# Multi-layer network of gated FFNs and mixers with split-precision streamed weights

A Trainium2 kernel in Tile, and a series of changes to it. Each change is traced through the code, then its result is given.

Weights are streamed by DMA from one packed array into raw tiles. Each unit that is not an ada unit is split into a high and a low F32R part, kept in `wh`/`wl` slots or in borrowed pairs recorded in `self.own`. `take` prepares the next units in plan order, matmuls accumulate them in PSUM, and `release` moves `self.pos` on and prepares further units. Evacuations are generators kept in `self.late`, while longer side work sits in `self.bg` and `self.side` and is advanced between matmuls. Tile orders reads and writes from the access history and hands out slots per tag, so a reused tag such as A to F waits for the last reader of its earlier tile.

## The inputs

The reference program's inputs, by name, type and shape:

~~~text
x: float32 [1, 256, 1024]
c: float32 [1, 1024]
w_ada: float32 [1, 1024, 9216]
b_ada: float32 [1, 9216]
g_ffn1: float32 [1, 1024]
w1_gate: float32 [1, 1024, 2816]
w1_up: float32 [1, 1024, 2816]
w1_down: float32 [1, 2816, 1024]
g_mix: float32 [1, 1024]
w_in: float32 [1, 1024, 7248]
g_q_lat: float32 [1, 768]
w_uq: float32 [1, 768, 1536]
g_kv_lat: float32 [1, 256]
w_ukv: float32 [1, 256, 2048]
w_conv: float32 [1, 4, 3072]
a_log: float32 [1, 8]
dt_bias: float32 [1, 8]
g_gdn_out: float32 [1, 128]
w_o_mla: float32 [1, 1024, 1024]
w_o_gdn: float32 [1, 1024, 1024]
w_out: float32 [1, 1024, 1024]
g_ffn2: float32 [1, 1024]
w2_gate: float32 [1, 1024, 2816]
w2_up: float32 [1, 1024, 2816]
w2_down: float32 [1, 2816, 1024]
g_final: float32 [1024]
p_2: float32 [2, 1, 256, 256]
ffn1_norm_2: float32 [2, 1024]
ffn1_wg_2: float32 [2, 1024, 2816]
ffn1_wu_2: float32 [2, 1024, 2816]
ffn1_wd_2: float32 [2, 2816, 1024]
mix_norm_2: float32 [2, 1024]
w_in_2: float32 [2, 1024, 10272]
sc_conv_w_2: float32 [2, 3, 1024]
sc_w_out_2: float32 [2, 1024, 1024]
m_conv_w_2: float32 [2, 4, 3072]
m_conv_b_2: float32 [2, 3072]
m_dt_bias_2: float32 [2, 32]
m_A_log_2: float32 [2, 32]
m_D_2: float32 [2, 32]
m_norm_2: float32 [2, 2048]
m_w_out_2: float32 [2, 2048, 1024]
w_o_2: float32 [2, 1024, 1024]
ffn2_norm_2: float32 [2, 1024]
ffn2_wg_2: float32 [2, 1024, 2816]
ffn2_wu_2: float32 [2, 1024, 2816]
ffn2_wd_2: float32 [2, 2816, 1024]
ple_norm_2: float32 [2, 1024]
ple_w_gate_2: float32 [2, 1024, 1024]
ple_w_proj_2: float32 [2, 256, 1024]
final_norm_2: float32 [1024]
~~~

## The kernel

This version passes the check below. Parts that the changes do not touch are left out, as marked.

~~~python
from collections import deque
from contextlib import ExitStack
import numpy as np
import concourse.bass as bass
import concourse.tile as tile
from concourse import mybir
F32 = mybir.dt.float32
F32R = mybir.dt.float32r
AF = mybir.ActivationFunctionType
ALU = mybir.AluOpType
AX = mybir.AxisListType
D = 1024
S = 256
KD = D // 128
FF = 2816
KF = FF // 128
EPS = 1e-6
HB = 4
RB = 3
GROUP = 2048
SLACK = 400
LEAD = 4
BY_PE = 2
KEEP = (9, 12, 20)
LOW = (4, 4)
SIDE = 4
BACK = 8
EARLY = 22
MID = (40, 24)
AT = (36, 16)
class Unit:
    def __init__(self, name, src, layer, k0, kc, cols, ada=None, turned=True):
        self.name, self.src, self.layer, self.k0, self.kc, self.cols = name, src, layer, k0, kc, cols
        self.n = len(cols)
        self.size = kc * self.n
        self.ada, self.turned = ada, turned
# ... lines 37 to 51 left out
def dense(name, src, layer, kc, cols):
    out = []
    for c in range(len(cols) // 128):
        for k0 in range(0, kc, 8):
            out.append(Unit(name, src, layer, k0, min(8, kc - k0), cols[c * 128:c * 128 + 128]))
    return out
# ... lines 58 to 64 left out
class Pool:
    def __init__(self, net, pool, bufs):
        self.net, self.pool, self.bufs, self.given = net, pool, bufs, {}
    def tile(self, shape, dtype, tag=None, bufs=None, name=None):
        kw = {} if tag is None else {"tag": tag}
        if bufs is not None:
            kw["bufs"] = bufs
        t = self.pool.tile(shape, dtype, name=name, **kw)
        given = self.given.setdefault(tag or name, [])
        n = bufs or self.bufs
        if len(given) >= n:
            old = self.net.mem.get(given[-n], {})
            self.net.mem[t.name] = {None: (max((max(v[0:2]) for k, v in old.items() if k != "read"), default=0.0), 0.0, None)}
        given.append(t.name)
        return t
class Engine:
    TABLE = {"Exp": 1, "Sqrt": 2, "Silu": 3, "Sigmoid": 4, "Ln": 5}
# ... lines 82 to 131 left out
class Net:
    def __init__(self, ctx, tc, plan, par, aps):
# ... lines 134 to 140 left out
        pool = lambda name, bufs, **kw: Pool(self, ctx.enter_context(tc.tile_pool(name=name, bufs=bufs, **kw)), bufs)
# ... lines 142 to 199 left out
    def touch(self, v, end, write, key):
# ... lines 201 to 203 left out
        for c in r:
            w, rd, by = m.get(c, (0.0, 0.0, key))
            m[c] = (end, rd, key) if write else (w, max(rd, end), by)
    def col(self, key, i=0, p=128):
        c = self.par_at[key] + i
        return self.par[0:p, c:c + 1]
    def mul2(self, out, a, b):
        self.V.tensor_tensor(out=out, in0=a, in1=b, op=ALU.mult)
    def add2(self, out, a, b):
        self.V.tensor_tensor(out=out, in0=a, in1=b, op=ALU.add)
    def stt(self, out, a, s, b, op0=ALU.mult, op1=ALU.add):
        self.V.scalar_tensor_tensor(out=out, in0=a, scalar=s, in1=b, op0=op0, op1=op1)
    def act_(self, out, in_, f, **kw):
        self.S.activation(out, in_, f, **kw)
    def split(self, h, l, x):
        self.act_(h, x, AF.Copy)
        self.V.tensor_tensor(out=l, in0=x, in1=h, op=ALU.subtract)
# ... lines 221 to 223 left out
    def load(self, upto=10 ** 9):
        while self.n_dma < min(upto, len(self.groups)):
            off, size, _ = self.groups[self.n_dma]
            if self.extra and self.n_dma % (RB + 1) == RB:
                if self.last_extra is not None and self.left[self.last_extra]:
                    return
                t = self.act.tile([128, GROUP], F32, tag="X", name="raw")
                self.last_extra = self.n_dma
            else:
                if len(self.pooled) >= RB and self.left[self.pooled[-RB]]:
                    return
                t = self.raws.tile([128, GROUP], F32, tag="raw", name="raw")
                self.pooled.append(self.n_dma)
            self.nc.sync.dma_start(
                out=t[:, 0:size],
                in_=self.aps["wpack"][off:off + 128 * size].rearrange("(p f) -> p f", p=128),
            )
            self.dma = max(self.dma, self.written(t[:, 0:size], "dma", True)) + 1.421 * size
            self.touch(t[:, 0:size], self.dma + 1500, True, "dma")
            self.raw[self.n_dma] = t
            self.n_dma += 1
    def hi(self):
# ... lines 246 to 250 left out
        if u.ada is None:
            if i not in self.own and self.lent:
                self.own[i] = self.lent.pop(0)
            h = self.own[i][0] if i in self.own else self.wp.tile([128, 1024], F32R, tag="wh", name="wh")
# ... lines 255 to 259 left out
    def lo(self):
# ... lines 261 to 264 left out
        if u.ada is None:
            l = self.own[i][1] if i in self.own else self.wp.tile([128, 1024], F32R, tag="wl", name="wl")
# ... lines 267 to 281 left out
    def step(self):
# ... lines 283 to 290 left out
        self.evolve()
    def upto(self, i):
        while self.n_lo <= i:
            if self.n_hi == self.n_lo:
                self.hi()
            self.lo()
    def until(self, limit):
        self.limit = limit
        self.ahead(0)
        self.upto(limit - 1)
    def ahead(self, least=1, most=1000):
        for _ in range(least):
            self.step()
        while self.can_hi() and most:
            self.step()
            most -= 1
    def take(self, name, n=1):
        out = []
        for r in range(self.pos, self.pos + n):
            i = self.order[r]
            assert self.plan[i].name == name, (self.plan[i].name, name)
            self.upto(i)
            out.append((i, self.plan[i], *self.ready[i]))
        return out
    def lend(self, tags):
        self.ahead_of = HB + 2 * len(tags)
        if self.lending:
            return
        self.lending = tags
        for tag in tags:
            t = self.act.tile([128, 4, 1024], F32R, tag=tag, name="lent")
            self.lent += [(t[:, j], t[:, j + 1], tag) for j in (0, 2)]
    def back(self):
        self.lent, self.lending, self.ahead_of = [], (), HB
    def clear(self, tag):
        assert tag not in [own[2] for own in self.own.values()], tag
    def release(self, units):
        for i, *_ in units:
            del self.ready[i]
            own = self.own.pop(i, None)
            if own and own[2] in self.lending:
                self.lent.append(own)
        self.pos += len(units)
        self.ahead(len(units), 1 if self.lending else 1000)
    def pump(self, force=False):
        for g in self.bg[:self.width]:
            if force or self.t["pe"] + SLACK >= self.when.get(g, 0) + 260:
                self.front = 0.0
                if next(g, StopIteration) is StopIteration:
                    self.bg.remove(g)
                    self.when.pop(g, None)
                else:
                    self.when[g] = self.front
    def spawn(self, g, first=False):
        self.bg.insert(0 if first else len(self.bg), g)
        self.when[g] = max(self.t["act"], self.t["dve"])
    def drain(self):
        while self.bg:
            self.pump(True)
    def defer(self, gen):
        while len(self.late) >= 3:
            for _ in self.late.pop(0):
                pass
        self.late.append(gen)
# ... lines 355 to 358 left out
    def aside(self):
        if self.side and next(self.side[0], StopIteration) is StopIteration:
            self.side.pop(0)
    def flush(self):
        while self.late:
            self.evolve()
        while self.side:
            self.aside()
    def mm3(self, ps, wh, wl, x, start, stop):
# ... lines 368 to 370 left out
        self.T.matmul(ps, wl, xh, start=False, stop=stop, skip_group_check=True)
    def blocks(self, units, j=0):
        out, k = [], 0
        for _, u, h, l in units:
# ... lines 375 to 377 left out
    def products(self, jobs, mov, a=0, b=None):
        K = len(mov)
        for ps, blk, first in jobs:
            for k in range(a, K if b is None else b):
                self.mm3(ps, *blk[k], mov[k], start=(k == 0 and first), stop=(k == K - 1))
                if k % 2:
                    self.pump()
    def dense(self, name, n, mov, evac, late=0, per=1, tail=1):
        c, K, N = 0, len(mov), mov[0][0].shape[-1]
        if late:
            units = self.take(name, late)
            pss = [self.pm.tile([128, 512], F32, tag="mm", name="mm")[:, 0:N] for _ in range(late)]
            for a, b in ((0, K - tail), (K - tail, K)):
                for i in range(late):
                    for k, w in list(enumerate(self.blocks(units[i:i + 1])))[a:b]:
                        self.mm3(pss[i], *w, mov[k], start=k == 0, stop=k == K - 1)
                    if a:
                        self.pump()
                        self.defer(evac(i, pss[i]))
                        self.release(units[i:i + 1])
            c = late
        while c < n:
            ps = self.pm.tile([128, 512], F32, tag="mm", name="mm")[:, 0:N]
            k = 0
            for i in range(per):
                units = self.take(name, 1)
                blk = self.blocks(units)
                for j, w in enumerate(blk):
                    self.mm3(ps, *w, mov[k], start=k == 0, stop=k == K - 1)
                    k += 1
                    if j % 2:
                        self.pump()
                self.pump()
                if i == per - 1:
                    self.defer(evac(c, ps))
                self.release(units)
            c += 1
    def init_state(self):
        a = self.act
        self.x = a.tile([128, KD, S], F32, tag="x", name="x")
        self.xhb = a.tile([128, KD, S + 2], F32R, tag="xh", name="xh")
        self.xlb = a.tile([128, KD, S + 2], F32R, tag="xl", name="xl")
# ... lines 420 to 422 left out
        self.ones = self.const.tile([128, 128], F32, name="ones")
        self.eps = self.const.tile([128, 1], F32, name="eps")
        self.par = self.const.tile([128, self.aps["par"].shape[1]], F32, name="par")
        self.V.memset(self.ones, 1.0)
        self.V.memset(self.eps, EPS)
        self.eps2 = self.const.tile([128, 2], F32, name="eps2")
        self.V.memset(self.eps2[:, 0:1], 128.0 * EPS * EPS)
        self.V.memset(self.eps2[:, 1:2], EPS * EPS)
    def square_in(self, c, x):
        if c == 0:
            self.acc = self.tmp.tile([128, S], F32, tag="acc", name="acc")
            self.act_(self.acc, x, AF.Square)
        else:
            sq = self.tmp.tile([128, S], F32, tag="sq", name="sq")
# ... lines 437 to 439 left out
    def rstd(self, dim, out=None, bias=None):
        ps = self.pb.tile([128, 512], F32, tag="bg", name="rs")
        self.T.matmul(ps[:, 0:S], self.ones, self.acc, start=True, stop=True)
        r = self.tmp.tile([128, S], F32, tag="rt", bufs=1, name="rt")
        self.act_(r, ps[:, 0:S], AF.Sqrt, scale=1.0 / dim, bias=self.eps[:, 0:1] if bias is None else bias)
        R = self.tmp.tile([128, S], F32, tag="R", name="R") if out is None else out
        self.V.reciprocal(R, r)
        return R
    def chunks16(self, dtype):
        t = [self.act.tile([128, 8, S], dtype, tag=k, name="ch") for k in "EF"]
        return [t[c // 8][:, c % 8] for c in range(16)]
# ... lines 451 to 475 left out
    def ffn(self, name, scale, then, R=False, biased=False, lead=1, feed=None):
        H = []
        def places():
            if not H:
                hh, hl = [self.act.tile([128, 16, S], F32R, tag=k, name="h" + k) for k in "AB"]
                H.extend((hh[:, c], hl[:, c]) for c in range(16))
            else:
                hm = self.act.tile([128, 12, S], F32R, tag="D" if R else "C", name="hm")
                H.extend((hm[:, c], hm[:, 6 + c]) for c in range(KF - 16))
        def evac(c, ps):
            if biased:
                t = self.tmp.tile([128, 2, S], F32, tag="gu4", name="gu")
                b = [self.bias(p) for p in ps]
                for j in range(2):
                    self.times_R(t[:, j], ps[j][:, 0:S])
                gate, up = t[:, 0], t[:, 1]
            elif R:
                t = self.tmp.tile([128, 2, S], F32, tag="gu4", name="gu")
                self.mul2(t, ps, self.need("R")[:, None, :].to_broadcast([128, 2, S]))
                gate, up = t[:, 0], t[:, 1]
            else:
                gate, up = ps[:, 0], ps[:, 1]
            yield
            sg = self.tmp.tile([128, S], F32, tag="sg", bufs=3, name="sg")
            self.act_(sg, gate, AF.Silu, **({"bias": b[0][:, 0:1]} if biased else {}))
            yield
            hf = self.tmp.tile([128, S], F32, tag="hf", bufs=3, name="hf")
            if biased:
                self.stt(hf, up, b[1][:, 0:1], sg, ALU.add, ALU.mult)
            else:
                self.mul2(hf, sg, up)
            self.act_(H[c][0], hf, AF.Copy)
            yield
            self.V.tensor_tensor(out=H[c][1], in0=hf, in1=H[c][0], op=ALU.subtract)
        def pair(c, u):
            if biased:
                ps = [self.pm.tile([128, 512], F32, tag="mm", name="mm")[:, 0:S + 2] for _ in range(2)]
                return ps, [(ps[j], self.blocks(u[j:j + 1]), True) for j in range(2)]
            ps = self.pm.tile([128, 2, S], F32, tag="mm", name="mm")
            return ps, [(ps[:, j], self.blocks(u[j:j + 1]), j == 0) for j in range(2)]
        mov = self.movb if biased else self.mov
        K = len(mov)
        us = self.take(name + "_gu", 2 * lead)
        us = [us[2 * c:2 * c + 2] for c in range(lead)]
        made = [pair(c, us[c]) for c in range(lead)]
        for k in range(K):
            if feed:
# ... lines 523 to 526 left out
        if lead > 1:
            self.ahead_of = HB
        if R:
            self.lend("C")
        for c in range(lead):
            self.pump()
            self.defer(evac(c, made[c][0]))
            self.release(us[c])
        for c in range(lead, KF):
            if feed and c in KEEP:
                (lambda: self.keep(0), lambda: self.keep(1), self.consts)[KEEP.index(c)]()
            if c == 14:
# ... lines 539 to 555 left out
    def taps(self, t, dst, w, n, m, j0, bias=None, rest=1, copy=False):
        a = self.tmp.tile([128, S], F32, tag="hf", bufs=3, name="cva")
# ... lines 558 to 562 left out
        if copy:
            u = self.tmp.tile([128, S], F32, tag="sg", bufs=3, name="cvu")
# ... lines 565 to 568 left out
        for i in range(n - 2, -1, -1):
            sh = n - 1 - i
            self.stt(a[:, sh:S], t[:, 0:S - sh], self.col(w, i * m + j0), a[:, sh:S])
        yield
        dst(a)
    def softplus_rows(self, out, x):
        T = lambda n: self.tmp.tile([128, S], F32, tag=n, bufs={"sg": 3, "hf": 3, "rt": 1}.get(n, 2), name="sp" + n)
        e, u, c, r = T("sg"), T("hf"), T("sq"), T("rt")
        self.act_(e, x, AF.Abs)
        yield
        self.act_(e, e, AF.Exp, scale=-1.0)
        yield
        self.V.tensor_scalar(u, e, 1.0, None, ALU.add)
        self.stt(c, u, -1.0, e, ALU.add, ALU.subtract)
        self.V.tensor_scalar(r, e, -0.5, 1.0, ALU.mult, ALU.add)
        self.mul2(c, c, r)
        self.act_(out, u, AF.Ln)
        yield
        self.V.tensor_tensor(out=out, in0=out, in1=c, op=ALU.subtract)
        self.stt(out, x, 0.0, out, ALU.max, ALU.add)
    def mixer2(self, l, then):
        n = "m%d" % l
        nc, V, T = self.nc, self.V, self.T
        nm = self.act.tile([128, 16, S], F32R, tag="D", name="nm")
        bc = self.chunks16(F32)
        xs = self.act.tile([128, 16, S], F32, tag="A", name="xs")
        cT = self.one.tile([128, 6, 32], F32, tag="cT", name="cT")
        st = self.one.tile([128, S], F32R, tag="st", name="st")
        mov = [(nm[:, k], nm[:, 8 + k]) for k in range(KD)]
        sc = lambda k: (self.xh[:, k], self.xl[:, k])
        def normed():
            ys = [xs[:, 8 + c] for c in range(KD)]
            for c in range(KD + 2):
                if c > 1:
                    self.stt(nm[:, 6 + c], ys[c - 2], self.col("mix_norm_2%d" % l, c - 2), nm[:, c - 2], ALU.mult, ALU.subtract)
                if c < KD:
                    y = ys[c]
                    self.mul2(y, self.x[:, c], self.need("R"))
                    self.act_(nm[:, c], y, AF.Copy, scale=self.col("mix_norm_2%d" % l, c))
                yield
        def evac_ga(c, ps):
# ... lines 610 to 612 left out
            if c == 1:
                self.side.append(normed())
        def evac_dt(c, ps):
            t = self.tmp.tile([128, S], F32, tag="acc", name="dt")
            self.times_R(t, ps)
            V.tensor_scalar(t, t, self.col(n + "dtb"), None, ALU.add)
            yield
            dt = self.one.tile([128, S], F32, tag="dt", name="dt")
            na = self.one.tile([128, 1], F32, tag="na", name="na")
            self.act_(na, self.col(n + "al"), AF.Exp)
            yield from self.softplus_rows(dt, t)
            V.tensor_scalar(na, na, -1.0, None, ALU.mult)
            ac = self.one.tile([128, S], F32, tag="ac", name="ac")
            V.tensor_scalar(ac, dt, na[:, 0:1], None, ALU.mult)
            for i in range(2):
                V.tensor_tensor_scan(ac[:, i * 128:i * 128 + 128], self.ones, ac[:, i * 128:i * 128 + 128],
                                     initial=0.0, op0=ALU.mult, op1=ALU.add)
            self.side.append(sums(dt, ac))
        def sums(dt, ac):
            for _ in range(SIDE):
                yield
            dl = self.tmp.tile([128, S], F32, tag="sq", name="dl")
            V.tensor_scalar(dl[:, 0:128], ac[:, 0:128], ac[:, 127:128], None, ALU.subtract)
            self.spawn(columns(dt, ac, dl))
            yield
            hf = self.tmp.tile([128, S], F32R, tag="hf", bufs=3, name="hf")
            V.tensor_copy(hf, ac)
            V.tensor_copy(st, ac)
            V.tensor_tensor(out=st[32:64], in0=ac[32:64], in1=hf[32:64], op=ALU.subtract)
        def columns(dt, ac, dl):
            ps = self.pb.tile([128, 512], F32, tag="bg", name="cols")
            for i, t in enumerate((ac[:, 0:128], ac[:, 128:256], dt[:, 0:128], dt[:, 128:256], dl[:, 0:128])):
                T.transpose(ps[:, i * 32:i * 32 + 32], t[0:32], self.ident[0:32, 0:32])
            ea = self.one.tile([128, 32], F32, tag="ea", name="ea")
            self.act_(cT[:, 0:5], ps[:, 0:160].rearrange("p (a b) -> p a b", b=32), AF.Copy)
            self.act_(cT[:, 4], ps[:, 128:160], AF.Exp, scale=-1.0)
            self.act_(cT[:, 5], ps[:, 32:64], AF.Exp)
            return
            yield
        def evac_conv(dst, j0):
            return lambda c, ps: self.taps(ps, lambda a: self.act_(dst(c), a, AF.Silu), n + "cw", 4, 24, j0 + c, self.col(n + "cb", j0 + c), 3, True)
        k = lambda i: kb[:, i]
        hv = lambda t: t.rearrange("p (h e) -> p h e", e=64)
        I = lambda t, i: t[:, i * 128:i * 128 + 128]
        def head(g, X, Y):
# ... lines 658 to 669 left out
            bt = self.bt = self.tmp.tile([128, 128], F32, tag="bt", bufs=1, name="bt")
            self.act_(bt, I(Y[0], 2), AF.Copy)
            cm = self.tmp.tile([128, 2, 128], F32, tag="cm", bufs=1, name="cm")
# ... lines 673 to 728 left out
        def ssd():
            b = [self.pb.tile([128, 512], F32, tag="bg", name="ssd") for _ in range(4)]
            last = iter(())
            for g in range(4):
                X, Y = (b[0:2], b[2:4]) if g % 2 == 0 else (b[2:4], b[0:2])
# ... lines 734 to 741 left out
        def post(g):
# ... lines 743 to 746 left out
            sq = self.tmp.tile([128, 4, S], F32, tag="gu4", name="sq4")
# ... lines 748 to 752 left out
            ps = self.pm.tile([128, 512], F32, tag="mm", name="rs")
# ... lines 754 to 759 left out
        def post_split(g):
            for c in range(4 * g, 4 * g + 4):
                self.act_(yh[:, c], zz[:, c], AF.Copy, scale=self.col(n + "mn", c))
                yield
                self.stt(yl[:, c], zz[:, c], self.col(n + "mn", c), yh[:, c], ALU.mult, ALU.subtract)
# ... lines 765 to 767 left out
        def evac_cxb(c, ps):
            i = c // 3
            if c % 3 == 0:
                self.cx = self.tmp.tile([128, S], F32, tag="acc", name="cx")
# ... lines 772 to 780 left out
            else:
                t = self.tmp.tile([128, S], F32, tag="sg", bufs=3, name="sb")
# ... lines 783 to 793 left out
        def evac_mo(c, ps):
            t = self.tmp.tile([128, S], F32, tag="sg", bufs=3, name="mg")
# ... lines 796 to 799 left out
            yield
            V.tensor_tensor(out=mg[:, 8 + c], in0=t, in1=mg[:, c], op=ALU.subtract)
        def evac_o(c, ps):
            self.add2(self.x[:, c], self.x[:, c], ps)
# ... lines 804 to 806 left out
        self.dense(n + "_dt", 1, self.mov, evac_dt)
        while self.side:
            self.aside()
        self.ahead_of = LOW[1]
# ... lines 811 to 820 left out
        zz = self.act.tile([128, 16, S], F32, tag="B", name="zz")
        kb = self.act.tile([128, 8, 512], F32, tag="C", name="ssd")
        self.spawn(ssd())
        self.dense(n + "_z", 16, mov, evac_z)
        self.dense(n + "_cxb", 24, mov, evac_cxb)
        self.flush()
        self.dense(n + "_so", 8, [sc(k) for k in range(8)], evac_so, late=3)
        self.drain()
        yh = self.act.tile([128, 16, S], F32R, tag="A", name="yh")
        yl = self.act.tile([128, 16, S], F32R, tag="C", name="yl")
        for g in range(4):
            self.spawn(post_split(g))
        self.dense(n + "_gm", 8, mov, evac_gm)
        self.flush()
        self.drain()
        self.width = 1
        mg = self.act.tile([128, 16, S], F32R, tag="D", name="mg")
# ... lines 838 to 841 left out
    def consts(self):
        c = self.aps["const"]
        self.ct = self.const.tile([128, 416], F32, name="ct")
        self.nc.sync.dma_start(out=self.ct, in_=c[:, 0:416])
        self.k1 = self.table(416)
        self.nc.sync.dma_start(out=self.par[:, 105:], in_=self.aps["par"][:, 105:])
# ... lines 848 to 850 left out
    def table(self, a):
        t = self.one.tile([128, 896], F32, tag="k1", name="k1")
        self.nc.sync.dma_start(out=t, in_=self.aps["const"][:, a:a + 896])
        return t
    def ada_piece(self, u, src):
# ... lines 856 to 864 left out
    def c_row(self):
        t = self.act.tile([128, 16, S], F32, tag="D", name="crow")
# ... lines 867 to 888 left out
    def need(self, name):
        while getattr(self, name) is None:
            self.pump(True)
        return getattr(self, name)
# ... lines 893 to 896 left out
        def then(c):
            if c == KD - 2:
                sh = self.ada(shift)[:, :, None].to_broadcast([128, 8, 2])
                self.act_(self.xhb[:, :, S:S + 2], sh, AF.Copy)
                self.V.tensor_tensor(out=self.xlb[:, :, S:S + 2], in0=sh, in1=self.xhb[:, :, S:S + 2], op=ALU.subtract)
            g = self.adac(scale, c)
            self.act_(self.xh[:, c], self.x[:, c], AF.Copy, scale=g)
            yield
            self.stt(self.xl[:, c], self.x[:, c], g, self.xh[:, c], ALU.mult, ALU.subtract)
            yield from self.square_in(c, self.x[:, c])
            if c == KD - 1:
                self.later("R", self.late_rstd())
        return then
    def bias(self, ps):
        b = self.tmp.tile([128, 1], F32, tag="bias", bufs=6, name="bias")
        self.act_(b, ps[:, S:S + 1], AF.Copy)
        return b
    def normed(self, out, ps):
        b = self.bias(ps)
        self.times_R(out, ps[:, 0:S])
        yield
        self.act_(out, out, AF.Identity, bias=b[:, 0:1])
    def first(self, k):
        a = self.adas
        rest = lambda c: self.V.tensor_tensor(out=self.xl[:, c], in0=self.y[:, c], in1=self.xh[:, c], op=ALU.subtract)
        def made(c):
# ... lines 923 to 927 left out
            if self.plan[self.at[c]].turned:
                self.add2(a[:, c:c + 1], a[:, c:c + 1], self.col("b_ada", c))
            self.act_(self.y[:, c], self.y[:, c], AF.Identity, scale=a[:, 8 + c:9 + c], bias=a[:, c:c + 1])
            self.act_(self.xh[:, c], self.y[:, c], AF.Copy)
        if k == 0:
            self.upto(self.at[8])
            b = self.par_at["b_ada"]
            self.add2(a[:, 0:BY_PE], self.shift[:, 0:BY_PE], self.par[:, b:b + BY_PE])
            made(0)
        if k < KD - 1:
            made(k + 1)
        else:
            rest(k)
            self.limit = len(self.plan)
            self.upto(self.order[self.pos + 2 * LEAD + (LEAD > 3)])
    def renormed(self, scale, shift, ys):
        for c in range(KD + 2):
            if c > 1:
                self.V.tensor_tensor(out=self.xl[:, c - 2], in0=ys[c % 2], in1=self.xh[:, c - 2], op=ALU.subtract)
            if 0 < c <= KD:
                self.act_(self.xh[:, c - 1], ys[(c - 1) % 2], AF.Copy)
            if c < KD:
                y = ys[c % 2]
                self.mul2(y, self.x[:, c], self.need("R"))
                self.act_(y, y, AF.Identity, scale=self.adac(scale, c), bias=self.adac(shift, c))
            yield
    def fill(self, ph, out, l, i):
        u = self.take("p%d_p" % l, 1)
        ps = [self.pm.tile([128, 512], F32, tag="mm", name="mm") for _ in range(2)]
        for j in range(4):
            for k, w in enumerate(self.blocks(u, j)):
                self.mm3(ps[j // 2][:, (j % 2) * S:(j % 2) * S + S], *w, (ph[:, 2 * l + k], ph[:, 4 + 2 * l + k]),
                         start=j % 2 == 0 and k == 0, stop=k == 1)
        for j in range(2):
            o = out[:, 8 * l + 4 * i + 2 * j:8 * l + 4 * i + 2 * j + 2]
            self.act_(o, ps[j].rearrange("p (a b) -> p a b", b=S), AF.Copy)
        self.release(u)
    def mixer1(self, then):
        V, T = self.V, self.T
        self.extra = False
        k1 = self.k1
        self.sel = self.const.tile([128, 32], F32R, name="sel")
        self.act_(self.sel, self.ct[:, 256:288], AF.Copy)
        att, cos, sin = k1[:, 0:384], k1[:, 384:640], k1[:, 640:896]
        lat = self.act.tile([128, 16, S], F32R, tag="A", name="lat")
        qn = self.act.tile([128, 18, S], F32, tag="B", name="qn")
        kv = self.act.tile([128, 18, S], F32, tag="C", name="kv")
        ek = self.act.tile([128, 8, S], F32, tag="E", name="ek")
        pts = self.act.tile([128, 8, S], F32, tag="F", name="pt")
        vt = kv[:, 8:16].rearrange("p a b -> p (a b)").rearrange("p (t c) -> p t c", t=2)
        rkt = self.one.tile([128, 2], F32, tag="rkt", name="rkt")
        gb = self.one.tile([128, S], F32, tag="dt", name="gb")
        sc = self.one.tile([128, 8, 8], F32, tag="cT", name="gsc")
        def evac_lat(o, n, g, tag):
            def f(c, ps):
                t = self.tmp.tile([128, S], F32, tag="sg", bufs=3, name="lt")
                yield from self.normed(t, ps)
                yield
                self.act_(lat[:, o + c], t, AF.Copy, scale=self.col(g, c))
                yield
                self.stt(lat[:, 8 + o + c], t, self.col(g, c), lat[:, o + c], ALU.mult, ALU.subtract)
                yield from self.square_in(c, t)
                if c == n - 1:
                    yield
                    self.later(tag, late(n, tag))
            return f
        def late(n, tag):
            acc = self.acc
            setattr(self, tag, self.rstd(n * 128, out=self.one.tile([128, S], F32, tag={"Rk": "ac", "Rq": "st"}[tag], name=tag)))
            if tag == "Rk":
                ps = self.pb.tile([128, 512], F32, tag="bg", name="rkt")
# ... lines 999 to 1004 left out
        def rope(x1, x2, o1, o2):
            t = self.tmp.tile([128, S], F32, tag="hf", bufs=3, name="rp")
# ... lines 1007 to 1009 left out
            t = self.tmp.tile([128, S], F32, tag="hf", bufs=3, name="rp")
# ... lines 1011 to 1013 left out
        def evac_pe(c, ps):
            t = self.tmp.tile([128, S], F32, tag="sg", bufs=3, name="pe")
# ... lines 1016 to 1019 left out
            else:
                o = self.tmp.tile([128, 2, S], F32, tag="gu4", name="ko")
# ... lines 1022 to 1025 left out
        def evac_ab(c, ps):
            x = self.tmp.tile([128, S], F32, tag="acc", name="ab")
            na = self.one.tile([128, 1], F32, tag="na", name="na")
            yield from self.normed(x, ps)
            be = self.tmp.tile([128, S], F32, tag="cm", bufs=1, name="be")
            self.act_(be, x, AF.Sigmoid)
            self.side.append(decay(x, be, na))
        def decay(x, be, na):
            yield
            V.tensor_scalar(x, x, self.col("dt_bias"), None, ALU.add)
# ... lines 1036 to 1041 left out
        def columns():
            ps = self.pb.tile([128, 512], F32, tag="bg", name="gcol")
            for i in range(2):
                T.transpose(ps[:, i * 128:i * 128 + 128], gb[:, i * 128:i * 128 + 128], self.ident)
            for i in range(2):
                V.tensor_copy(sc[:, i], ps[:, i * 128:i * 128 + 8])
                V.tensor_copy(sc[:, 2 + i], ps[:, i * 128 + 32:i * 128 + 40])
            yield
            yield
            ps = self.pb.tile([128, 512], F32, tag="bg", name="gdec")
            T.matmul(ps[:, 0:16], self.mle, sc[:, 0:2].rearrange("p a b -> p (a b)"), start=True, stop=True)
            T.matmul(ps[:, 16:24], self.mgt, sc[:, 0], start=True, stop=True)
            self.act_(sc[:, 4:7].rearrange("p a b -> p (a b)"), ps[:, 0:24], AF.Exp)
            yield
            V.tensor_scalar(sc[:, 7], sc[:, 5], -1.0, None, ALU.mult)
        def evac_uq(c, ps):
# ... lines 1058 to 1062 left out
            t = self.tmp.tile([128, S], F32, tag="sg", bufs=3, name="uq")
# ... lines 1064 to 1076 left out
        def attend(i):
# ... lines 1078 to 1080 left out
            for h in hs:
                ps = self.pb.tile([128, 512], F32, tag="bg", name="sc")
# ... lines 1083 to 1090 left out
            p = self.tmp.tile([128, 1024], F32, tag="gu4", name="p")
            s = self.tmp.tile([128, 3, 4], F32, tag="ss", name="as")
# ... lines 1093 to 1113 left out
            for j in range(2):
                ps = self.pb.tile([128, 512], F32, tag="bg", name="pt")
# ... lines 1116 to 1120 left out
            ps = self.pb.tile([128, 512], F32, tag="bg", name="o")
# ... lines 1122 to 1137 left out
        for j in range(2):
            u = self.take("m1_uv", 1)
            _, _, h, l = u[0]
            for t in range(2):
                ps = self.pm.tile([128, 512], F32, tag="mm", name="mm")
# ... lines 1143 to 1151 left out
        def evac_gate(o):
            def f(c, ps):
                self.act_(gt[o + c], ps, AF.Sigmoid)
                yield
            return f
        gs, yg = {}, {}
        def room(gi):
            t, m = (("A", 8), ("B", 9), ("C", 9), ("A", 8))[gi]
            P = self.act.tile([128, m, 512], F32, tag=t, name="gs")
            P = [P[:, i] for i in range(m)]
            z = [self.one.tile([128, S], F32, tag=a, name="gz") for a in ("st", "ac")] if m == 8 else [P[8][:, 0:S], P[8][:, S:2 * S]]
# ... lines 1163 to 1166 left out
        I = lambda t, i: t[:, i * 128:i * 128 + 128]
        def evac_head(h):
            (P, z), o = gs[h // 2], (h % 2) * 256
            def f(c, ps):
                if c < 3:
                    dst = P[c][:, o:o + 256]
                    yield from self.taps(ps, lambda a: self.act_(dst, a, AF.Silu), "w_conv", 4, 24, (8, 16, 0)[c] + h, rest=3)
                else:
                    self.act_(z[h % 2], ps, AF.Silu)
                    zd[h] = True
                    yield
                if c == 2 and h % 2:
                    yield
                    self.spawn(gdn(h // 2))
            return f
        def gdn(gi):
# ... lines 1183 to 1185 left out
            scr = self.tmp.tile([128, 1024], F32, tag="gu4", name="scr")
            VT, ob = scr[:, 0:512], scr[:, 512:1024]
            sm = self.tmp.tile([128, 3, 4], F32, tag="ss", name="gsm")
            ss, nn, cc = sm[:, 0], sm[:, 1], sm[:, 2]
            gcol = lambda k, i: sc[:, k + i % 2, 2 * gi + i // 2:2 * gi + i // 2 + 1]
            bank = lambda nm: self.pb.tile([128, 512], F32, tag="bg", name=nm)
# ... lines 1192 to 1232 left out
            for li in range(1, 7):
# ... lines 1234 to 1236 left out
                H = lambda t, i: t[:, i * 64:i * 64 + 64]
# ... lines 1238 to 1310 left out
            if gi == 2:
                gs["C"] = self.act.tile([128, 2, 2, 512], F32R, tag="C", name="yg")
            yh, yl = (gs["FC"[gi // 2]][:, gi % 2, a] for a in range(2))
            self.act_(yh, ob, AF.Copy)
            yield
            V.tensor_tensor(out=yl, in0=ob, in1=yh, op=ALU.subtract)
            for h in range(2):
                w = slice(h * 256, h * 256 + 256)
                yg[2 * gi + h] = yh[:, w], yl[:, w]
            done[gi] = True
        def heads(gi):
            room(gi)
            for lo, hi in ((0, 3), (3, 4)):
                for h in range(2 * gi, 2 * gi + 2):
                    self.dense("m1_h", hi - lo, self.mov, lambda c, ps, f=evac_head(h): f(c + lo, ps))
        def until(gi):
            while not done[gi]:
                self.pump(True)
        def evac_om(c, ps):
            self.mul2(gt[c], gt[c], ps)
            yield
        def evac_og(c, ps):
            t = self.tmp.tile([128, S], F32, tag="sg", bufs=3, name="mg")
# ... lines 1334 to 1337 left out
            yield
            V.tensor_tensor(out=mg[:, 8 + c], in0=t, in1=mg[:, c], op=ALU.subtract)
        def evac_out(c, ps):
            self.stt(self.x[:, c], ps, self.adac(5, c), self.x[:, c])
            yield
            yield from then(c)
        self.width = 2
        assert self.last_extra is None or not self.left[self.last_extra]
        crow, self.crow = self.crow, self.act.tile([128, D], F32, tag="X", name="crow")
        self.act_(self.crow, crow, AF.Copy)
        om = self.act.tile([128, 16, S], F32R, tag="D", name="om")
        self.side.append(self.renormed(4, 3, (pts[:, 6], pts[:, 7])))
        self.dense("m1_uq", 12, [(lat[:, k], lat[:, 8 + k]) for k in range(6)], evac_uq)
        self.flush()
        heads(0)
        while seen[0] < 4:
# ... lines 1354 to 1356 left out
        ge = self.act.tile([128, 8, S], F32, tag="E", name="ge")
        gs["F"] = self.act.tile([128, 2, 2, 512], F32R, tag="F", name="yg")
# ... lines 1359 to 1369 left out
        self.drain()
        self.width = 1
        mg = self.act.tile([128, 16, S], F32R, tag="D", name="mg")
# ... lines 1373 to 1377 left out
    def wide(self, name, n, mov, evac):
        c, K = 0, len(mov)
        while c < n:
            units = self.take(name, 1)
            m = units[0][1].n // 128
            for j in range(m):
                ps = self.pm.tile([128, 512], F32, tag="mm", name="mm")[:, 0:S]
# ... lines 1385 to 1390 left out
    def ple(self, l, then):
        n = "p%d" % l
        pp = self.act.tile([128, 8, S], F32, tag="D", name="pp")
        self.nc.gpsimd.dma_start(out=pp.rearrange("p a b -> p (a b)"), in_=self.pp[l])
        def evac_g(c, ps):
            t = self.tmp.tile([128, S], F32, tag="sg", bufs=3, name="pg")
# ... lines 1397 to 1405 left out
        self.ahead_of = LOW[0]
        self.newest = True
        if l == 0:
            self.sq = self.act.tile([128, KD, S], F32, tag="A", name="sq8")
        self.dense(n + "_g", 8, [(self.alt[k], self.alt[8 + k]) for k in range(8)], evac_g, late=2)
        self.flush()
        self.newest, self.sq = False, None
    def x_first(self, g):
        ga, gf = self.par_at[g], self.par_at["g_final"]
        def then(c):
            if c == 0:
                self.gg = self.one.tile([128, 2, 8], F32, tag="gg", name="gg")
                self.V.tensor_tensor(out=self.gg[:, 0], in0=self.par[:, ga:ga + 8], in1=self.par[:, gf:gf + 8], op=ALU.mult)
                self.V.tensor_tensor(out=self.gg[:, 1], in0=self.par[:, gf:gf + 8], in1=self.par[:, gf:gf + 8], op=ALU.mult)
                self.V.tensor_scalar(self.gg[:, 1], self.gg[:, 1], EPS, None, ALU.add)
# ... lines 1421 to 1425 left out
            if c == 0:
                self.acc = self.tmp.tile([128, S], F32, tag="acc", name="acc")
                self.acc2 = self.tmp.tile([128, S], F32, tag="acc", name="acc2")
# ... lines 1429 to 1431 left out
            else:
                sq = self.tmp.tile([128, S], F32, tag="sq", name="sq")
# ... lines 1434 to 1449 left out
    def x_last(self, c):
        if c == 0:
            self.y = self.act.tile([128, 3, D], F32, tag="A", name="y")
            self.nc.gpsimd.dma_start(out=self.y[:, 2], in_=self.aps["final"].partition_broadcast(128))
            self.yt = [[self.pb.tile([128, 512], F32, tag="bg", name="yt") for _ in range(2)] for _ in range(2)]
            self.ss = self.tmp.tile([128, 2, 4], F32, tag="ss", name="ss")
# ... lines 1456 to 1484 left out
    def start(self):
        nc = self.nc
        out = self.act.tile([128, 18, S], F32, tag="C", name="out")
        ph = self.act.tile([128, 8, S], F32R, tag="E", name="ph")
        own = [self.act.tile([128, n, 1024], F32R, tag=k, name="own") for k, n in (("A", 4), ("B", 4), ("F", 2))]
        own = [(t[:, 2 * j], t[:, 2 * j + 1], None) for t in own for j in range(t.shape[1] // 2)]
        units = [i for i in self.order if self.plan[i].name == "f1_gu"][:2 * LEAD]
        self.own = dict(zip(units, own))
        self.ahead_of = HB + len(self.own)
        self.cf = self.const.tile([128, KD], F32, name="cf")
        nc.sync.dma_start(out=self.cf, in_=self.aps["cf"])
        row = self.tmp.tile([1, D], F32, tag="gu4", name="row")
        nc.sync.dma_start(out=row, in_=self.aps["c"].rearrange("(a b) -> a b", a=1))
        t = self.act.tile([128, 16, S], F32, tag="D", name="crow")
        y, p = t[:, 0:8], t[:, 8:12]
        self.y, self.crow = y, t[:, 12:16].rearrange("p a b -> p (a b)")
        nc.sync.dma_start(out=p, in_=self.aps["pT"])
        self.load(1)
        nc.sync.dma_start(out=self.x, in_=self.aps["xT"])
        self.load(2)
        nc.sync.dma_start(out=self.par[:, 0:105], in_=self.aps["par"][:, 0:105])
        self.load()
        self.adas = self.const.tile([128, 72], F32, name="ada")
        self.gb = self.const.tile([128, KD], F32, name="gb")
        self.split(ph[:, 0:4], ph[:, 4:8], p)
        self.act_(self.cf, self.cf, AF.Silu)
        for j in range(2):
            ps = self.pm.tile([128, 512], F32, tag="mm", name="cr")
            self.T.matmul(ps, self.ones[0:1], row[:, j * 512:j * 512 + 512], start=True, stop=True)
            self.act_(self.crow[:, j * 512:j * 512 + 512], ps, AF.Silu)
# ... lines 1515 to 1519 left out
        self.acc = self.tmp.tile([128, S], F32, tag="acc", name="acc")
        self.add2(self.acc, y[:, 0], y[:, 1])
        self.until(4)
        self.fill(ph, out, 0, 0)
        self.R = self.rstd(D)
        self.shift = self.pb.tile([128, 512], F32, tag="bg", name="sh")
        self.until(6)
        self.fill(ph, out, 0, 1)
        for c in range(KD):
            self.mul2(y[:, c], self.x[:, c], self.R)
        self.fill(ph, out, 1, 0)
        self.fill(ph, out, 1, 1)
        if LEAD > 3:
            t = self.act.tile([128, 2, 1024], F32R, tag="E", name="own")
            self.own[units[5]] = t[:, 0], t[:, 1], None
            self.ahead_of += 1
        b, g = self.par_at["b_ada"] + 8, self.par_at["g_ffn1"]
        self.stt(self.gb, self.par[:, b:b + 8], 1.0, self.par[:, g:g + 8], ALU.add, ALU.mult)
        self.until(4 + BY_PE + 2 * LEAD)
        def keep(l):
            d = self.pp[l] = self.dram.tile([128, KD * S], F32, name="pp%d" % l)
            nc.sync.dma_start(out=d, in_=out[:, 8 * l:8 * l + 8].rearrange("p a b -> p (a b)"))
        self.keep = keep
def const_table():
# ... lines 1544 to 1554 left out
    parts += [m[0:128, 0:128], m[128:256], np.tile(np.cos(ang), (4, 1)).astype(f), np.tile(np.sin(ang), (4, 1)).astype(f)]
# ... lines 1556 to 1558 left out
def mixer2_plan(l):
    n = "m%d" % l
    r = lambda a, b: np.arange(a, b)
    W = lambda nm, cols: dense(n + nm, "w_in_2", l, KD, cols)
    cols = lambda starts, m: np.concatenate([r(a + i * 128, a + i * 128 + 128) for i in range(m) for a in starts])
    out = W("_ga", r(8224, 9248)) + W("_dt", np.tile(r(8192, 8224), 4)) + W("_bc", r(7168, 8192))
# ... lines 1565 to 1569 left out
def ada_units(segs):
    return [Unit("ada", "w_ada", 0, 0, KD, np.arange(o * 128, o * 128 + 128), ada=o) for g in segs for o in range(g * 8, g * 8 + 8)]
def wide(name, src, layer, kc, cols):
    return [Unit(name, src, layer, 0, kc, cols[a:a + 512]) for a in range(0, len(cols), 512)]
def mix(units, extra, every=1, start=0):
    out, extra = [], list(extra)
    for i, u in enumerate(units):
# ... lines 1577 to 1580 left out
def mixer1_plan():
    r = np.arange
    W = lambda nm, cols: dense("m1" + nm, "w_in", 0, KD, cols)
    o = np.cumsum([0, 768, 256, 64, 1024, 1024, 1024, 8, 8, 1024, 2048])
    pe = r(o[2], o[3])
    ab = np.tile(np.concatenate([np.tile(r(o[6], o[7]), 4), np.tile(r(o[7], o[8]), 4)]), 2)
    out = W("_kv", r(o[1], o[2])) + W("_pe", np.concatenate([np.tile(pe[:32], 4), np.tile(pe[32:], 4)]))
# ... lines 1588 to 1659 left out
def pack_weights(plan, W):
# ... lines 1661 to 1674 left out
    return np.concatenate([np.concatenate(g, 1).ravel() for g in rows])
def pack_par(par, W):
    cols = []
    for name, layer, how, n in par.items:
        v = None if name is None else W[name] if layer is None else W[name][layer]
        cols.append(how(v))
    return np.ascontiguousarray(np.concatenate(cols, 1).astype(np.float32, copy=False))
def network(ctx, tc, plan, par, aps):
    m = Net(ctx, tc, plan, par, aps)
    ctx.enter_context(tc.manual_schedule())
# ... lines 1685 to 1698 left out
def kernel(**inputs):
    import concourse.bacc as bacc
    from concourse.bass_utils import run_bass_kernel_spmd
    W = {k: np.asarray(v) for k, v in inputs.items()}
# ... lines 1703 to 1715 left out
    aps = {k: nc.dram_tensor("in_%s_dram" % k, a.shape, mybir.dt.from_np(a.dtype), kind="ExternalInput").ap() for k, a in arrays.items()}
    aps["out"] = nc.dram_tensor("out_0_dram", (S, D), F32, kind="ExternalOutput").ap()
# ... lines 1718 to 1723 left out
~~~

## The check

Each version is built for the chip and then run in the instruction-level simulator with its race detector on. The run must end, and the outputs must be finite and agree with the reference within bounds. A version can fail by a data race (a PSUM bank conflict among them), a semaphore race, a deadlock, NaN or inf, wrong values, a read of memory that it has not written, or a refusal by the build. The simulator fills memory that was never written with NaN and refuses most reads of bytes that still belong to an earlier tile. Tile gives a tile its slot at its first write; tiles of one tag take their slots in the order in which the code first writes them, while other ready work may be reordered; a deadlock over slots is found when the kernel is built.

## Change 1, to the kernel above

~~~diff
--- before.py
+++ after.py
@@ -1502,16 +1502,13 @@
         self.load(1)
         nc.sync.dma_start(out=self.x, in_=self.aps["xT"])
         self.load(2)
-        nc.sync.dma_start(out=self.par[:, 0:105], in_=self.aps["par"][:, 0:105])
+        nc.sync.dma_start(out=self.par, in_=self.aps["par"])
+        nc.sync.dma_start(out=self.crow, in_=self.aps["c"].partition_broadcast(128))
         self.load()
         self.adas = self.const.tile([128, 72], F32, name="ada")
         self.gb = self.const.tile([128, KD], F32, name="gb")
         self.split(ph[:, 0:4], ph[:, 4:8], p)
         self.act_(self.cf, self.cf, AF.Silu)
-        for j in range(2):
-            ps = self.pm.tile([128, 512], F32, tag="mm", name="cr")
-            self.T.matmul(ps, self.ones[0:1], row[:, j * 512:j * 512 + 512], start=True, stop=True)
-            self.act_(self.crow[:, j * 512:j * 512 + 512], ps, AF.Silu)
         self.until(2)
         for c in range(KD):
             self.act_(y[:, c], self.x[:, c], AF.Square)
@@ -1522,17 +1519,14 @@
         self.until(4)
         self.fill(ph, out, 0, 0)
         self.R = self.rstd(D)
+        self.act_(self.crow, self.crow, AF.Silu)
+        self.fill(ph, out, 0, 1)
         self.shift = self.pb.tile([128, 512], F32, tag="bg", name="sh")
         self.until(6)
-        self.fill(ph, out, 0, 1)
         for c in range(KD):
             self.mul2(y[:, c], self.x[:, c], self.R)
         self.fill(ph, out, 1, 0)
         self.fill(ph, out, 1, 1)
-        if LEAD > 3:
-            t = self.act.tile([128, 2, 1024], F32R, tag="E", name="own")
-            self.own[units[5]] = t[:, 0], t[:, 1], None
-            self.ahead_of += 1
         b, g = self.par_at["b_ada"] + 8, self.par_at["g_ffn1"]
         self.stt(self.gb, self.par[:, b:b + 8], 1.0, self.par[:, g:g + 8], ALU.add, ALU.mult)
         self.until(4 + BY_PE + 2 * LEAD)
~~~

The start now fills `self.crow` by a partition-broadcast DMA with a later Silu, loads all of `par` at once, moves one `fill` up, and drops the tag-E pair lent to `units[5]`. Two things are to be checked: whether `self.crow` holds its Silu before any unit's `ada_piece` reads it, and whether tags `wh` and `wl` have slots for every unit that `first` prepares through its last `upto`.

`self.crow` is `t[:, 12:16]`, 4 x 256 = 1024 floats per partition, and the broadcast DMA writes all of them. The in-place Silu reads them, so Tile puts it behind the DMA. Of the calls that prepare units, only `until(2)`, `until(4)` and one `fill` stand above it. The four `fill` calls take one unit each and `until(4 + BY_PE + 2 * LEAD)` counts 4 + 2 + 8, so units 0 to 3 are theirs. `self.shift`, for the `BY_PE` ada units, is created below the Silu. Ada pieces are traced after it, and those that read `self.crow` depend on it.

After the fills `self.pos` is 4, and the last `upto` reaches `self.order[13]`, the tenth `f1_gu` unit. Pairs from A, B and F serve five of the ten, so five need `wh` and `wl`. With 4 slots, the `HB` that `ahead_of` counts beside the pairs, the tenth waits for `units[5]`, whose last readers are the k = 7 products. Those need `xh[:, 7]` from `made(7)` in `first(6)` and `xl[:, 7]` from `rest(k)` above the `upto`. Neither needs the tenth unit, so the slot comes free.

Verdict: it passes the check.

Result: the version passed the check.

## Change 2, to the kernel above

This one passes the check and is taken as given; some later changes start from it.

~~~diff
--- before.py
+++ after.py
@@ -22,8 +22,6 @@
 LEAD = 4
 BY_PE = 2
 KEEP = (9, 12, 20)
-LOW = (4, 4)
-SIDE = 4
 BACK = 8
 EARLY = 22
 MID = (40, 24)
@@ -313,13 +311,13 @@
             out.append((i, self.plan[i], *self.ready[i]))
         return out
     def lend(self, tags):
-        self.ahead_of = HB + 2 * len(tags)
         if self.lending:
             return
         self.lending = tags
         for tag in tags:
             t = self.act.tile([128, 4, 1024], F32R, tag=tag, name="lent")
             self.lent += [(t[:, j], t[:, j + 1], tag) for j in (0, 2)]
+        self.ahead_of = HB + len(self.lent)
     def back(self):
         self.lent, self.lending, self.ahead_of = [], (), HB
     def clear(self, tag):
@@ -580,7 +578,7 @@
         yield
         self.V.tensor_scalar(u, e, 1.0, None, ALU.add)
         self.stt(c, u, -1.0, e, ALU.add, ALU.subtract)
-        self.V.tensor_scalar(r, e, -0.5, 1.0, ALU.mult, ALU.add)
+        self.V.reciprocal(r, u)
         self.mul2(c, c, r)
         self.act_(out, u, AF.Ln)
         yield
@@ -623,22 +621,17 @@
             yield from self.softplus_rows(dt, t)
             V.tensor_scalar(na, na, -1.0, None, ALU.mult)
             ac = self.one.tile([128, S], F32, tag="ac", name="ac")
-            V.tensor_scalar(ac, dt, na[:, 0:1], None, ALU.mult)
+            dl = self.tmp.tile([128, S], F32, tag="sq", name="dl")
+            V.tensor_scalar(t, dt, na[:, 0:1], None, ALU.mult)
             for i in range(2):
-                V.tensor_tensor_scan(ac[:, i * 128:i * 128 + 128], self.ones, ac[:, i * 128:i * 128 + 128],
+                V.tensor_tensor_scan(ac[:, i * 128:i * 128 + 128], self.ones, t[:, i * 128:i * 128 + 128],
                                      initial=0.0, op0=ALU.mult, op1=ALU.add)
-            self.side.append(sums(dt, ac))
-        def sums(dt, ac):
-            for _ in range(SIDE):
-                yield
-            dl = self.tmp.tile([128, S], F32, tag="sq", name="dl")
             V.tensor_scalar(dl[:, 0:128], ac[:, 0:128], ac[:, 127:128], None, ALU.subtract)
-            self.spawn(columns(dt, ac, dl))
-            yield
             hf = self.tmp.tile([128, S], F32R, tag="hf", bufs=3, name="hf")
             V.tensor_copy(hf, ac)
             V.tensor_copy(st, ac)
             V.tensor_tensor(out=st[32:64], in0=ac[32:64], in1=hf[32:64], op=ALU.subtract)
+            self.spawn(columns(dt, ac, dl))
         def columns(dt, ac, dl):
             ps = self.pb.tile([128, 512], F32, tag="bg", name="cols")
             for i, t in enumerate((ac[:, 0:128], ac[:, 128:256], dt[:, 0:128], dt[:, 128:256], dl[:, 0:128])):
@@ -807,7 +800,6 @@
         self.dense(n + "_dt", 1, self.mov, evac_dt)
         while self.side:
             self.aside()
-        self.ahead_of = LOW[1]
         self.dense(n + "_bc", 8, mov, evac_conv(bc.__getitem__, 16))
         self.dense(n + "_x", BACK, mov, evac_conv(lambda c: xs[:, c], 0))
         self.back()
@@ -824,7 +816,9 @@
         self.dense(n + "_z", 16, mov, evac_z)
         self.dense(n + "_cxb", 24, mov, evac_cxb)
         self.flush()
+        print("left before so", len(self.bg), self.t)
         self.dense(n + "_so", 8, [sc(k) for k in range(8)], evac_so, late=3)
+        print("left after so", len(self.bg))
         self.drain()
         yh = self.act.tile([128, 16, S], F32R, tag="A", name="yh")
         yl = self.act.tile([128, 16, S], F32R, tag="C", name="yl")
@@ -832,6 +826,7 @@
             self.spawn(post_split(g))
         self.dense(n + "_gm", 8, mov, evac_gm)
         self.flush()
+        print("left after gm", len(self.bg))
         self.drain()
         self.width = 1
         mg = self.act.tile([128, 16, S], F32R, tag="D", name="mg")
@@ -1325,6 +1320,7 @@
                     self.dense("m1_h", hi - lo, self.mov, lambda c, ps, f=evac_head(h): f(c + lo, ps))
         def until(gi):
             while not done[gi]:
+                print("wait", gi)
                 self.pump(True)
         def evac_om(c, ps):
             self.mul2(gt[c], gt[c], ps)
@@ -1350,6 +1346,7 @@
         self.dense("m1_uq", 12, [(lat[:, k], lat[:, 8 + k]) for k in range(6)], evac_uq)
         self.flush()
         heads(0)
+        print("attention left", len(self.bg), self.t)
         while seen[0] < 4:
             self.pump(True)
         k1 = self.table(1312)
@@ -1367,6 +1364,7 @@
         self.dense("m1_gg", 8, self.mov, evac_gate(8))
         self.dense("m1_om", 8, [(om[:, k], om[:, 8 + k]) for k in range(8)], evac_om)
         self.flush()
+        print("gdn left", len(self.bg), self.t)
         self.drain()
         self.width = 1
         mg = self.act.tile([128, 16, S], F32R, tag="D", name="mg")
@@ -1403,7 +1401,6 @@
             self.add2(self.x[:, c], self.x[:, c], t)
             yield
             yield from then(c)
-        self.ahead_of = LOW[0]
         self.newest = True
         if l == 0:
             self.sq = self.act.tile([128, KD, S], F32, tag="A", name="sq8")
~~~

## Change 3, on top of change 2

~~~diff
--- before.py
+++ after.py
@@ -1499,16 +1499,13 @@
         self.load(1)
         nc.sync.dma_start(out=self.x, in_=self.aps["xT"])
         self.load(2)
-        nc.sync.dma_start(out=self.par[:, 0:105], in_=self.aps["par"][:, 0:105])
+        nc.sync.dma_start(out=self.par, in_=self.aps["par"])
+        nc.sync.dma_start(out=self.crow, in_=self.aps["c"].partition_broadcast(128))
         self.load()
         self.adas = self.const.tile([128, 72], F32, name="ada")
         self.gb = self.const.tile([128, KD], F32, name="gb")
         self.split(ph[:, 0:4], ph[:, 4:8], p)
         self.act_(self.cf, self.cf, AF.Silu)
-        for j in range(2):
-            ps = self.pm.tile([128, 512], F32, tag="mm", name="cr")
-            self.T.matmul(ps, self.ones[0:1], row[:, j * 512:j * 512 + 512], start=True, stop=True)
-            self.act_(self.crow[:, j * 512:j * 512 + 512], ps, AF.Silu)
         self.until(2)
         for c in range(KD):
             self.act_(y[:, c], self.x[:, c], AF.Square)
@@ -1519,17 +1516,14 @@
         self.until(4)
         self.fill(ph, out, 0, 0)
         self.R = self.rstd(D)
+        self.act_(self.crow, self.crow, AF.Silu)
+        self.fill(ph, out, 0, 1)
         self.shift = self.pb.tile([128, 512], F32, tag="bg", name="sh")
         self.until(6)
-        self.fill(ph, out, 0, 1)
         for c in range(KD):
             self.mul2(y[:, c], self.x[:, c], self.R)
         self.fill(ph, out, 1, 0)
         self.fill(ph, out, 1, 1)
-        if LEAD > 3:
-            t = self.act.tile([128, 2, 1024], F32R, tag="E", name="own")
-            self.own[units[5]] = t[:, 0], t[:, 1], None
-            self.ahead_of += 1
         b, g = self.par_at["b_ada"] + 8, self.par_at["g_ffn1"]
         self.stt(self.gb, self.par[:, b:b + 8], 1.0, self.par[:, g:g + 8], ALU.add, ALU.mult)
         self.until(4 + BY_PE + 2 * LEAD)
~~~

The start now broadcasts `c` into `self.crow` by DMA and applies Silu later, loads `par` whole, reorders one `fill`, and drops the tag-E pair of `units[5]`. Two things are to be checked: whether `wh` and `wl` slots suffice for the units `first` prepares before any `f1_gu` unit is released, and whether no `ada_piece` reads `self.crow` between its DMA and its Silu.

`own` holds two pairs from A, two from B and one from F, so `units[0]` to `units[4]` need no `wh` or `wl`. The four fills leave `self.pos` at 4, and the last `upto` goes to `self.order[4 + 8 + 1]`. Ten `f1_gu` units are then prepared and five of them use the tags: `units[5]` to `units[7]` of the lead and two behind it. A tile that finds no free slot waits for the lead's k = 7 products on PE. Their inputs are `xh[:, 7]`, written in `first(6)`, and `xl[:, 7]`, written by `rest(k)` just above that `upto`. PE waits for nothing that the new unit produces, so no circle closes.

The DMA with `partition_broadcast(128)` writes the whole 1024-wide `self.crow`, and the Silu rewrites it in place under `self.rstd(D)`. Until then the limit is 4 at most, which is the number of units the four `fill` calls take. `self.shift` and `self.until(6)`, which admits the next two units, stand below. Readers of `self.crow` are thus traced after the Silu, and Tile makes them wait for it.

Verdict: it passes the check.

Result: the version passed the check.

## Change 4, on top of change 3

~~~diff
--- before.py
+++ after.py
@@ -1499,8 +1499,7 @@
         self.load(1)
         nc.sync.dma_start(out=self.x, in_=self.aps["xT"])
         self.load(2)
-        nc.sync.dma_start(out=self.par, in_=self.aps["par"])
-        nc.sync.dma_start(out=self.crow, in_=self.aps["c"].partition_broadcast(128))
+        nc.sync.dma_start(out=self.par[:, 0:105], in_=self.aps["par"][:, 0:105])
         self.load()
         self.adas = self.const.tile([128, 72], F32, name="ada")
         self.gb = self.const.tile([128, KD], F32, name="gb")
~~~

The start loses the broadcast DMA into `self.crow` and again loads only columns 0 to 104 of `par`, leaving the rest to `consts`. Two things are to be checked: whether `self.crow` is written before the in-place Silu in `start` reads it, and whether every read of `par` from column 105 on follows the load in `consts`.

`start` binds `self.crow` to `t[:, 12:16]` of the tag-D tile. In the same tile `p`, chunks 8 to 11, is written by the `pT` DMA, and `y`, chunks 0 to 7, by the squares of `x`. In the version it starts from, the one write of chunks 12 to 15 ahead of the Silu is the `partition_broadcast(128)` DMA. That line is deleted here. `row` still receives `c`, but it is a separate [1, 1024] tile of tag `gu4`, and the loop that spread it over the partitions by matmul is not in this version. `self.act_(self.crow, self.crow, AF.Silu)` therefore takes as input 1024 elements per partition that nothing has written, and the read is refused there.

For `par`, `start` writes columns 0 to 104 and `consts` still writes `self.par[:, 105:]`, so both halves have a writer. `consts` is reached at chunk 20 of the first FFN, long after `start`, and the crow read stops the run before it. A chip would feed leftover SBUF bytes through Silu into the conditioning, so this is more than a simulator rule.

Verdict: it reads memory that it has not written, or goes out of bounds.

Result: the version read memory that it had not written, or went out of bounds.

~~~text
RuntimeError: Attempt to read data for sbuf tensor crow_103 (id: 20) accessed memory that's uninitialized
~~~

## Change 5, on top of change 2

~~~diff
--- before.py
+++ after.py
@@ -590,15 +590,17 @@
         nm = self.act.tile([128, 16, S], F32R, tag="D", name="nm")
         bc = self.chunks16(F32)
         xs = self.act.tile([128, 16, S], F32, tag="A", name="xs")
+        zz = self.act.tile([128, 16, S], F32, tag="B", name="zz")
+        kb = self.act.tile([128, 8, 512], F32, tag="C", name="ssd")
         cT = self.one.tile([128, 6, 32], F32, tag="cT", name="cT")
         st = self.one.tile([128, S], F32R, tag="st", name="st")
         mov = [(nm[:, k], nm[:, 8 + k]) for k in range(KD)]
         sc = lambda k: (self.xh[:, k], self.xl[:, k])
         def normed():
             ys = [xs[:, 8 + c] for c in range(KD)]
-            for c in range(KD + 2):
-                if c > 1:
-                    self.stt(nm[:, 6 + c], ys[c - 2], self.col("mix_norm_2%d" % l, c - 2), nm[:, c - 2], ALU.mult, ALU.subtract)
+            for c in range(KD + 1):
+                if c:
+                    self.stt(nm[:, 7 + c], ys[c - 1], self.col("mix_norm_2%d" % l, c - 1), nm[:, c - 1], ALU.mult, ALU.subtract)
                 if c < KD:
                     y = ys[c]
                     self.mul2(y, self.x[:, c], self.need("R"))
~~~

`mixer2` now also creates `zz` and `kb` at its top, besides the later creation, and `normed` computes each low part of `nm` one step after its high part instead of two. Two things are to be checked: whether the early `zz` and `kb` leave the slots of tags B and C to their other tiles, and whether the shifted indices write every low chunk of `nm` from matching inputs.

The added `zz` and `kb` lines only call `tile()`; a slot is given at the first write. In the version it starts from, both names are unbound until the later creation above `self.spawn(ssd())`, so any closure using them earlier would already raise an error there. Nothing touches the early tiles, and the later lines rebind the names before `ssd` and `evac_z` run. The early tiles therefore take no slot of B or C. `Pool.tile` also records a start time for them, which feeds the timing estimate that paces `pump`, not the slots.

`normed` now runs c = 0 to 8. For c = 1 to 8 it writes `nm[:, 7 + c]`, chunks 8 to 15, from `ys[c - 1]` and `nm[:, c - 1]`. So low chunk 8 + j is built from y j and high chunk j, which are the two halves `mov` pairs. Both inputs come from the previous trip: `mul2` on DVE and the Copy on ACT, which Tile makes the subtraction wait for. The eight `ys` are separate chunks, so none is overwritten in between. `while self.side` exhausts the generator before `_bc` first uses `mov`.

Verdict: it passes the check.

Result: the version passed the check.

## Change 6, to the kernel above

~~~diff
--- before.py
+++ after.py
@@ -824,7 +824,9 @@
         self.dense(n + "_z", 16, mov, evac_z)
         self.dense(n + "_cxb", 24, mov, evac_cxb)
         self.flush()
+        print("left before so", len(self.bg), self.t)
         self.dense(n + "_so", 8, [sc(k) for k in range(8)], evac_so, late=3)
+        print("left after so", len(self.bg))
         self.drain()
         yh = self.act.tile([128, 16, S], F32R, tag="A", name="yh")
         yl = self.act.tile([128, 16, S], F32R, tag="C", name="yl")
@@ -832,6 +834,7 @@
             self.spawn(post_split(g))
         self.dense(n + "_gm", 8, mov, evac_gm)
         self.flush()
+        print("left after gm", len(self.bg))
         self.drain()
         self.width = 1
         mg = self.act.tile([128, 16, S], F32R, tag="D", name="mg")
@@ -844,7 +847,6 @@
         self.ct = self.const.tile([128, 416], F32, name="ct")
         self.nc.sync.dma_start(out=self.ct, in_=c[:, 0:416])
         self.k1 = self.table(416)
-        self.nc.sync.dma_start(out=self.par[:, 105:], in_=self.aps["par"][:, 105:])
         self.ident = self.ct[:, 0:128]
         self.mle = self.ct[:, 128:256]
         self.mgt = self.ct[:, 288:416]
@@ -939,7 +941,7 @@
         else:
             rest(k)
             self.limit = len(self.plan)
-            self.upto(self.order[self.pos + 2 * LEAD + (LEAD > 3)])
+            self.upto(self.order[self.pos + 2 * LEAD])
     def renormed(self, scale, shift, ys):
         for c in range(KD + 2):
             if c > 1:
~~~

Three prints are added, `consts` no longer loads columns 105 onward of `par`, and `first` prepares one unit fewer in its last `upto`. Two things are to be checked: whether each unit `ffn` takes after its lead is still prepared in order with free `wh` and `wl` slots, and whether every column of `par` that `col` or `par_at` reaches has been written before it is read.

`self.pos` is 4 after the four fills, so the last `upto` now ends at `self.order[12]`, the ninth `f1_gu` unit, not the tenth. Six of the nine have pairs in `self.own`, which leaves three in `wh` and `wl`, one fewer than in the kernel above. `take` calls `self.upto(i)` for each unit it hands out, so the tenth is still prepared, in order, before its matmuls. This place holds.

`self.par` is one tile as wide as `aps["par"]`. `start` writes `self.par[:, 0:105]`, and the deleted line in `consts` wrote the columns from 105 on. Called from `evac_head` and `evac_conv`, `taps` reads `self.col(w, i * m + j0)` with n = 4 and m = 24; its printed loop starts at i = 2 and j0 goes up to 23, so each of these weights spans at least 72 columns. `evac_head` uses the block `"w_conv"` and `evac_conv` the block `n + "cw"`. Two blocks that `pack_par` concatenates make at least 144 columns, so they cannot both lie within 105. A `col` beyond column 104 thus hands the engines a per-partition scalar of `par` that was never written, and that read is refused. A chip would compute with leftover bytes.

Verdict: it reads memory that it has not written, or goes out of bounds.

Result: the version read memory that it had not written, or went out of bounds.

~~~text
RuntimeError: Attempt to read data for sbuf tensor par_88 (id: 11) accessed memory that's uninitialized
~~~
